# A change to a kernel

A Trainium2 kernel in raw Bass. Each change is traced through the code before it is run; then its result is given, and at the end why.

## The inputs

From the reference program:

~~~python
D_MODEL = 1024
BATCH = 1
SEQ = 1024
DEPTH = 1
MIX_WIDTH = D_MODEL
ATTN_HEADS = 8
HEAD_DIM = 64
ATTN_WIDTH = ATTN_HEADS * HEAD_DIM
CONV_WIDTH = MIX_WIDTH - ATTN_WIDTH
CONV_KERNEL = 31
IN_COLS = 3 * ATTN_WIDTH + 2 * CONV_WIDTH
Q_BLOCK = 128
PEER_HEADS = 8
PEER_KEY_DIM = 128
PEER_HALF = PEER_KEY_DIM // 2
N_KEYS = 128
N_EXPERTS = N_KEYS * N_KEYS
PEER_TOPK = 16
PEER_CHUNK = 128
EPS = 1e-6
kernel_name = "hymba_sbattn_conformer_peer"
_drawn_inputs = setup_inputs
def setup_inputs(seed: int = 0) -> dict:
    key = jax.random.key(seed)
    ks = jax.random.split(key, 16)
    f32 = jnp.float32
    n = lambda k, shape, s: (jax.random.normal(k, shape, f32) * s)
    gain = lambda k, shape: 1.0 + 0.01 * jax.random.normal(k, shape, f32)
    return {
        "x": jax.random.normal(ks[0], (BATCH, SEQ, D_MODEL), f32),
        "norm_mix_g": gain(ks[1], (DEPTH, D_MODEL)),
        "w_in": n(ks[2], (DEPTH, D_MODEL, IN_COLS), D_MODEL ** -0.5),
        "q_norm_g": gain(ks[3], (DEPTH, HEAD_DIM)),
        "k_norm_g": gain(ks[4], (DEPTH, HEAD_DIM)),
        "attn_out_g": gain(ks[5], (DEPTH, ATTN_WIDTH)),
        "conv_w": n(ks[6], (DEPTH, CONV_KERNEL, CONV_WIDTH), CONV_KERNEL ** -0.5),
        "conv_b": n(ks[7], (DEPTH, CONV_WIDTH), 0.01),
        "conv_ln_g": gain(ks[8], (DEPTH, CONV_WIDTH)),
        "conv_ln_b": n(ks[9], (DEPTH, CONV_WIDTH), 0.01),
        "w_out": n(ks[10], (DEPTH, MIX_WIDTH, D_MODEL), MIX_WIDTH ** -0.5),
        "norm_ffn_g": gain(ks[11], (DEPTH, D_MODEL)),
        "peer_wq": n(ks[12], (DEPTH, D_MODEL, PEER_HEADS * PEER_KEY_DIM), D_MODEL ** -0.5),
        "peer_k1": n(ks[13], (DEPTH, PEER_HEADS, N_KEYS, PEER_HALF), PEER_HALF ** -0.5),
        "peer_k2": n(ks[14], (DEPTH, PEER_HEADS, N_KEYS, PEER_HALF), PEER_HALF ** -0.5),
        "peer_u": n(jax.random.fold_in(ks[15], 0), (DEPTH, N_EXPERTS, D_MODEL), D_MODEL ** -0.5),
        "peer_v": n(jax.random.fold_in(ks[15], 1), (DEPTH, N_EXPERTS, D_MODEL), PEER_HEADS ** -0.5),
    }
def setup_inputs(seed=0):
    import zlib
    import numpy as np
    out = dict(_drawn_inputs(seed))
    spreads = {}
    factors = {'norm_mix_g': 3.718,
     'q_norm_g': 6.516,
     'k_norm_g': 7.229,
     'attn_out_g': 23.767,
     'conv_b': 13.901,
     'conv_ln_g': 33.823,
     'conv_ln_b': 34.447,
     'norm_ffn_g': 21.361}
    for name, (base, spread) in spreads.items():
        noise = np.random.default_rng([zlib.crc32(name.encode()), seed]).standard_normal(out[name].shape)
        drawn = base * np.exp(spread * noise) if base else spread * noise
        out[name] = __import__('jax').numpy.asarray(drawn.astype(out[name].dtype))
    for name, factor in factors.items():
        out[name] = (out[name] * factor).astype(out[name].dtype)
    return out
~~~

## The kernel

This version passes the check below. Parts that the changes do not touch are left out, as marked.

~~~python
import numpy as np
import concourse.bass as bass
from concourse import mybir
F32 = mybir.dt.float32
BF16 = mybir.dt.bfloat16
I32 = mybir.dt.int32
U32 = mybir.dt.uint32
ALU = mybir.AluOpType
ACT = mybir.ActivationFunctionType
AXX = mybir.AxisListType.X
P = 128
SEQ, D = 1024, 1024
CHUNKS = SEQ // P
KT_D = D // P
HEADS, HD = 8, 64
AW = HEADS * HD
CW = D - AW
AB = AW // P
CB = CW // P
TAPS = 31
HALO = TAPS - 1
COLS = 3 * AW + 2 * CW
BANK = 512
PH, TOPK, NKEYS = 8, 16, 128
HALF = 64
ROWS = PH * TOPK
# ... lines 27 to 29 left out
RING = {"u": 6, "v": 7}
EARLY = 6 * TOPK
AHEAD = EARLY // TOPK
EARLY_RING = 8
# ... lines 34 to 71 stand in the diff
    return ROWS * c + e
def hold(eng, sem, value, passed):
    eng.wait_ge(sem, value)
    eng.sem_inc(passed, 1)
def later(i):
    return not isinstance(i, int) or i > 0
class Shared:
    pass
class Scratch:
    def __init__(self, queries, candidates, wide, top_v, top_i, best_v, best_i):
        self.queries, self.candidates, self.wide = queries, candidates, wide
        self.top_v, self.top_i, self.best_v, self.best_i = top_v, top_i, best_v, best_i
class Map:
    def __init__(self, nc, start):
        self.nc, self.at = nc, (start + 31) // 32 * 32
# ... lines 87 to 91 left out
def build(nc, x, norm_mix_g, w_in, q_norm_g, k_norm_g, attn_out_g, conv_w, conv_b, conv_ln_g,
# ... lines 93 to 106 left out
    qT = keep.tile("qT", [P, AB, P], F32)
    conv_in = keep.tile("conv_in", [P, CB, HALO + P], F32)
    acc = keep.tile("acc", [P, CB, P], F32)
    h_res = keep.tile("h_res", [P, D], F32)
# ... lines 111 to 114 left out
    experts = [keep.tile(f"experts{n}", [P, ROWS], I32) for n in range(2)]
    gates = [keep.tile(f"gates{n}", [P, ROWS], F32) for n in range(2)]
# ... lines 117 to 133 left out
    qT_spill = nc.dram_tensor("qT_spill", [CHUNKS, P, AW], F32, kind="Internal").ap()
    hT_spill = nc.dram_tensor("hT_spill", [P, CB, HALO + SEQ], F32, kind="Internal").ap()
    psum = nc.alloc_psum_tensor("psum", [P, 8, BANK], F32)
    S = Shared()
    S.ident = ident
    S.actT = actT
    S.keys_T = keys_T
    S.counting = counting
    S.h_res = h_res
    S.g_ffn = g_ffn
    S.hn_next = hn_next
    S.stat = stat
    S.gate_sum = gate_sum
    S.log_keep = log_keep
    S.relu_z = relu_z
    S.attT = actT
    S.experts = experts
    S.gates = gates
    S.dots = dots
    S.row_in = {kind: [nc.alloc_semaphore(f"{kind}_in{n}") for n in range(RING[kind])] for kind in "uv"}
    S.early_in = [nc.alloc_semaphore(f"early_in{n}") for n in range(EARLY_RING)]
    S.dotted = nc.alloc_semaphore("dotted")
    W = Scratch(log_keep[1][:, :].rearrange("p (h t) -> p h t", t=P), log_keep[0][:, 0:PH * CANDS],
                [r[:, :] for r in relu_z], top_v, top_i, best_v, best_i)
    S.q_in = nc.alloc_semaphore("q_in")
    S.c_in = nc.alloc_semaphore("c_in")
    S.wo_loaded = nc.alloc_semaphore("wo_loaded")
    S.tapped = nc.alloc_semaphore("tapped")
    S.conv_T = nc.alloc_semaphore("conv_T")
    S.bn_done = nc.alloc_semaphore("bn_done")
    S.ln_done = nc.alloc_semaphore("ln_done")
    S.ln_eps = nc.alloc_semaphore("ln_eps")
    S.ln_rooted = nc.alloc_semaphore("ln_rooted")
    S.ln_recip = nc.alloc_semaphore("ln_recip")
    S.cn_done = nc.alloc_semaphore("cn_done")
    S.cT_ready = nc.alloc_semaphore("cT_ready")
    S.swished = nc.alloc_semaphore("swished")
    S.z_ready = nc.alloc_semaphore("z_ready")
    S.abs_done = nc.alloc_semaphore("abs_done")
    S.exp_done = nc.alloc_semaphore("exp_done")
    S.ln_done1 = nc.alloc_semaphore("ln_done1")
    S.relu_done = nc.alloc_semaphore("relu_done")
    S.summed = nc.alloc_semaphore("summed")
    S.stick = nc.alloc_semaphore("stick")
    S.att_done = nc.alloc_semaphore("att_done")
    S.att_T = nc.alloc_semaphore("att_T")
    S.att_copied = nc.alloc_semaphore("att_copied")
    S.attended = nc.alloc_semaphore("attended")
    S.o_squared = nc.alloc_semaphore("o_squared")
    S.o_meaned = nc.alloc_semaphore("o_meaned")
    S.o_rooted = nc.alloc_semaphore("o_rooted")
    S.o_recip = nc.alloc_semaphore("o_recip")
    S.o_normed = nc.alloc_semaphore("o_normed")
    S.o_T = nc.alloc_semaphore("o_T")
    S.o_copied = nc.alloc_semaphore("o_copied")
    S.wq_loaded = nc.alloc_semaphore("wq_loaded")
    S.wq_first = nc.alloc_semaphore("wq_first")
    S.g_loaded = nc.alloc_semaphore("g_loaded")
    S.x_in = nc.alloc_semaphore("x_in")
    S.mixed = nc.alloc_semaphore("mixed")
    S.h_done = nc.alloc_semaphore("h_done")
    S.h_squared = nc.alloc_semaphore("h_squared")
    S.h_meaned = nc.alloc_semaphore("h_meaned")
    S.h_rooted = nc.alloc_semaphore("h_rooted")
    S.h_recip = nc.alloc_semaphore("h_recip")
    S.h_normed = nc.alloc_semaphore("h_normed")
    S.h_T = nc.alloc_semaphore("h_T")
    S.h_copied = nc.alloc_semaphore("h_copied")
    S.queried = nc.alloc_semaphore("queried")
    S.queries_copied = nc.alloc_semaphore("queries_copied")
    S.scored = nc.alloc_semaphore("scored")
    S.top8 = nc.alloc_semaphore("top8")
    S.index8 = nc.alloc_semaphore("index8")
    S.replaced = nc.alloc_semaphore("replaced")
    S.top16 = nc.alloc_semaphore("top16")
    S.index16 = nc.alloc_semaphore("index16")
    S.top_floated = nc.alloc_semaphore("top_floated")
    S.cand_done = nc.alloc_semaphore("cand_done")
    S.best8 = nc.alloc_semaphore("best8")
    S.bindex8 = nc.alloc_semaphore("bindex8")
    S.breplaced = nc.alloc_semaphore("breplaced")
    S.best16 = nc.alloc_semaphore("best16")
    S.bindex16 = nc.alloc_semaphore("bindex16")
    S.split = nc.alloc_semaphore("split")
    S.split_i = nc.alloc_semaphore("split_i")
    S.split_t = nc.alloc_semaphore("split_t")
    S.split_j = nc.alloc_semaphore("split_j")
    S.matched = nc.alloc_semaphore("matched")
    S.picked = nc.alloc_semaphore("picked")
    S.folded = nc.alloc_semaphore("folded")
    S.looked = nc.alloc_semaphore("looked")
    S.experts_done = nc.alloc_semaphore("experts_done")
    S.g_shifted = nc.alloc_semaphore("g_shifted")
    S.g_exped = nc.alloc_semaphore("g_exped")
    S.g_summed = nc.alloc_semaphore("g_summed")
    S.g_recip = nc.alloc_semaphore("g_recip")
    S.gates_done = nc.alloc_semaphore("gates_done")
    S.taken = nc.alloc_semaphore("taken")
    S.row_added = nc.alloc_semaphore("row_added")
    S.weighted = nc.alloc_semaphore("weighted")
    S.dve_passed = nc.alloc_semaphore("dve_passed")
# ... lines 235 to 242 left out
def phase0(block, nc, S, base, psum, ident, ident_b, mask, kT, vals, keys_T, w_kept, wo_sb, wq_sb, actT, qT,
# ... lines 244 to 251 left out
    x_in = m.tile("x_in", [P, D], F32)
# ... lines 253 to 269 left out
    ln_stat = m.tile("first_ln_stat", [P, 8], F32)
    spare = vals[:, CHUNKS - 2:, :].rearrange("p c n -> p (c n)")
    wide = m.tile("first_wide", [P, SEQ], F32)[:, :]
    W = Scratch(spare.rearrange("p (h t) -> p h t", t=P), spare[:, 0:PH * CANDS], [wide, wide],
# ... lines 274 to 297 left out
    S.kT_copied, S.qT_stored, S.hT_stored = kT_copied, qT_stored, hT_stored
# ... lines 299 to 302 left out
    o_norm, cn = soft[:, 0:AW], soft[:, AW:]
# ... lines 304 to 308 left out
    def _(sp):
# ... lines 310 to 361 left out
        for n, landed in enumerate((S.wq_first, S.wq_loaded)):
            at = slice(n * BANK, (n + 1) * BANK)
# ... lines 364 to 400 left out
    def _(pe):
# ... lines 402 to 499 left out
        mix, transpose_h, query, score_keys = tensor_front(nc, pe, S, W, (z_ps, z_ps), w_kept, w_kept)
# ... lines 501 to 523 left out
            first_attend()
            transpose_keys()
        def turn_back():
# ... lines 527 to 534 stand in the diff
            score_keys(0, 2)
            score_keys(0, 3)
        transpose_x(0)
        chunk(0, inside_v=lambda: transpose_qk(0))
        first_scores()
# ... lines 540 to 547 stand in the diff
        query_first()
        project(2, G, 1)
        project(2, Q, 0)
# ... lines 551 to 559 left out
        for i in range(3, CHUNKS):
# ... lines 561 to 563 left out
    def _(act):
        def square_x(i):
# ... lines 566 to 569 left out
            nc.scalar.activation(xn[:, :], x_in[:, :], ACT.Square, accum_out=x_stat[:, 0:1]).then_inc(x_squared, 1)
# ... lines 571 to 664 left out
        square_h, root_h, copy_h, copy_queries, exp_gates = scalar_front(nc, act, S, W, (z_ps, z_ps))
# ... lines 666 to 719 left out
    def _(dve):
# ... lines 721 to 878 left out
        convolve_first(1, 28, TAPS)
        for i, lo in zip(range(4, CHUNKS), range(0, EARLY, EARLY // 4)):
# ... lines 881 to 886 left out
            norm_qk(i)
            scale_qk(i)
# ... lines 889 to 902 stand in the diff
            if m == total - 1:
                product.then_inc(S.mixed, 1)
    def transpose_h(f):
        pe.wait_ge(S.h_normed, f + 1)
        for k in range(KT_D):
# ... lines 908 to 914 stand in the diff
            if later(f):
                pe.wait_ge(S.wq_loaded, 32)
# ... lines 917 to 923 stand in the diff
            product = nc.tensor.matmul(z[0][:, h * P:(h + 1) * P], wq_sb[:, k, h * P:(h + 1) * P],
                                       S.actT[:, k, :], start=k == 0, stop=k == KT_D - 1)
            if m in (total // 2 - 1, total - 1):
                product.then_inc(S.queried, 1)
    def score_keys(f, pair):
        bank = z[1 - pair // 2]
        if pair < 2 and z[0] is not z[1]:
            pe.wait_ge(S.queries_copied, 2 * f + 1)
        else:
            pe.wait_ge(S.queries_copied, 2 * f + 2)
        if z[0] is z[1] and pair == 2:
            pe.wait_ge(S.replaced, KEY_HALVES * f + PH)
            pe.wait_ge(S.index8, KEY_HALVES * f + PH)
        for h in (2 * pair, 2 * pair + 1):
            for half in range(2):
                at, rows = half * BANK + h % 4 * NKEYS, slice(half * HALF, (half + 1) * HALF)
                last = nc.tensor.matmul(bank[:, at:at + NKEYS], W.queries[rows, h, :], S.keys_T[rows, h, :],
                                        start=True, stop=True)
        last.then_inc(S.scored, 1)
    return mix, transpose_h, query, score_keys
def scalar_front(nc, act, S, W, z):
    def square_h(f):
        act.wait_ge(S.h_done, f + 1)
        act.wait_ge(S.cT_ready, f + 1)
        if later(f):
            act.wait_ge(S.taken, f)
            act.wait_ge(S.h_meaned, f)
        nc.scalar.activation(S.hn_next[:, :], S.h_res[:, :], ACT.Square, accum_out=S.stat[:, 4:5]).then_inc(S.h_squared, 1)
# ... lines 952 to 963 left out
    def copy_queries(f, part):
        act.wait_ge(S.queried, 2 * f + part + 1)
        nc.scalar.activation(W.queries[:, 4 * part:4 * part + 4, :],
                             z[0][:, part * BANK:(part + 1) * BANK].rearrange("p (h t) -> p h t", t=P),
                             ACT.Copy).then_inc(S.queries_copied, 1)
# ... lines 969 to 972 left out
def vector_front(nc, dve, S, W, z, rows_through):
    def score(h, half):
        at = half * BANK + h % 4 * NKEYS
# ... lines 976 to 979 left out
    cand = W.candidates.rearrange("p (h c) -> p h c", c=CANDS)
# ... lines 981 to 1033 left out
    def add_candidates(f, n):
        if n == 0:
            dve.wait_ge(S.index16, KEY_HALVES * (f + 1))
            nc.vector.tensor_copy(spread(floated, [[1, PH], [ROWS, 2], [PH, TOPK]]),
                                  W.top_i[:, :, :, :]).then_inc(S.top_floated, 1)
            return
        dve.wait_ge(S.top16, KEY_HALVES * (f + 1))
        first, rows, cols, at = (0, FULL, TOPK, 0) if n == 1 else (FULL, TOPK - FULL, STUB, WIDE)
        nc.vector.tensor_tensor(
            spread(cand[:, 0, at:], [[CANDS, PH], [cols, rows], [1, cols]]),
            spread(W.top_v[:, 0, 0, first:], [[2 * TOPK, PH], [1, rows], [0, cols]]),
            spread(W.top_v[:, 0, 1, :], [[2 * TOPK, PH], [0, rows], [1, cols]]), ALU.add).then_inc(S.cand_done, 1)
# ... lines 1046 to 1122 left out
    def look_up(f, n):
        half, step = n // 4, n % 4
        if step == 0:
            match(f, half)
        elif step == 1:
            pick(f, half)
        elif step == 2:
            fold(f, half, 0)
            fold(f, half, 1)
        else:
            fold(f, half, 2)
            fold(f, half, 3)
# ... lines 1135 to 1151 left out
def phase1(block, nc, S, W, base, psum, ident, ident_b, mask, kT, vals, keys_T, w_kept, wo_sb, wq_sb, actT, qT,
# ... lines 1153 to 1156 left out
    slots = {"u": [w_kept[:, n, :] for n in range(RING["u"])],
# ... lines 1158 to 1161 left out
    ln_stat = small.tile("ln_stat", [P, 8], F32)
# ... lines 1163 to 1166 left out
    o_norm = S.log_keep[0][:, 0:AW]
    cn = S.hn_next[:, 0:CW]
    y_out = S.hn_next
    y_ps = psum[:, 0:2, :].rearrange("p b n -> p (b n)")
# ... lines 1171 to 1176 left out
    y_stored = sem("y_stored")
    TAP_OPS = TAPS * CB
    row_in, dotted = S.row_in, S.dotted
    gelued, diagonal, h_added, y_copied, half_added = (
        sem("gelued"), sem("diagonal"), sem("h_added"), sem("y_copied"), sem("half_added"))
    weighted, row_added = S.weighted, S.row_added
# ... lines 1183 to 1191 stand in the diff
    in_side = lambda c, e: row_of(c, e) in SIDE
    def pe_rows(n):
        return n + 1 - len([t for t in SIDE if t <= n])
    def slot(kind, n):
        return slots[kind][n % RING[kind]]
# ... lines 1197 to 1200 left out
        before = n - RING[kind]
# ... lines 1202 to 1204 left out
    def u_at(c, s):
        if c != FIRST:
            return s
# ... lines 1208 to 1220 stand in the diff
            return [h] if s and s % (2 * TOPK) == 0 and h < PH - 1 else []
        return [s // TOPK - 1] if s and s % TOPK == 0 else []
    def units_of(f):
# ... lines 1224 to 1232 left out
    def over_chunks(step):
        step(None, 0)
        for f in range(1, CHUNKS):
            step(f - 1, f)
# ... lines 1237 to 1260 stand in the diff
    @block.gpsimd
    def _(pool):
        def step(c, f):
# ... lines 1264 to 1274 stand in the diff
            before = slot_before(kind, n)
            if before >= 0 and kind == "u":
                hold(pool, dotted, before + 1, pool_passed)
            elif n == 0:
                hold(pool, S.kT_copied, CHUNKS, pool_passed)
            elif n == 3:
                hold(pool, S.hT_stored, 16 * CHUNKS, pool_passed)
            elif n == RING["v"] - 2:
                hold(pool, dotted, EARLY, pool_passed)
            elif n == RING["v"] - 1:
                hold(pool, S.qT_stored, 16 * CHUNKS, pool_passed)
            elif before >= 0 and before in SIDE:
                hold(pool, side_added, SIDE.index(before) + 1, pool_passed)
            elif before >= 0:
                hold(pool, row_added, pe_rows(before), pool_passed)
            nc.gpsimd.indirect_dma_start(
                slot(kind, n), None, peer_u[0] if kind == "u" else peer_v[0],
                bass.IndirectOffsetOnAxis(S.experts[c % 2][:, e:e + 1], 0)).then_inc(landed(kind, n)[0], 16)
# ... lines 1293 to 1298 left out
    def _(pe):
        mix, transpose_h, query, score_keys = tensor_front(nc, pe, S, W, (z_ps, w_ps), wo_sb, wq_sb)
        def scores(f, a, u):
            lo_key, hi_key = bounds(f, u)
            z = z_of(f, a, u)
            if a == 0:
                pe.wait_ge(S.q_in, 16 * f)
# ... lines 1306 to 1340 left out
        def transpose_conv(f):
            pe.wait_ge(S.tapped, TAP_OPS * (f + 1))
            pe.wait_ge(S.stick, UNITS * (f + 1))
# ... lines 1344 to 1352 left out
        def transpose_o(f):
            pe.wait_ge(S.o_normed, f + 1)
            pe.wait_ge(S.att_copied, UNITS * (f + 1))
# ... lines 1356 to 1358 left out
        def add_h(c, j):
            pe.wait_ge(S.h_done, c + 1)
            nc.tensor.matmul(y_ps[:, j * BANK:(j + 1) * BANK], ident[:, :],
                             S.h_res[:, j * BANK:(j + 1) * BANK], start=False, stop=False).then_inc(h_added, 1)
        def add_row(c, e):
            n = row_of(c, e)
            pe.wait_ge(diagonal, pe_rows(n))
            pe.wait_ge(*landed("v", n))
            is_last = e == ROWS - 1
            for j in range(2):
                if e == 0 and later(c):
                    pe.wait_ge(y_copied, 2 * (c - 1) + j + 1)
                last = nc.tensor.matmul(y_ps[:, j * BANK:(j + 1) * BANK], diag[:, e % DIAGS, :],
                                        slot("v", n)[:, j * BANK:(j + 1) * BANK], start=e == 0,
                                        stop=is_last)
                if e == ROWS - 1 and j == 0:
# ... lines 1375 to 1419 stand in the diff
        for e in range(ROWS - LAG, ROWS):
            if not in_side(TAIL, e):
                add_row(TAIL, e)
    @block.scalar
    def _(act):
        square_h, root_h, copy_h, copy_queries, exp_gates = scalar_front(nc, act, S, W, (z_ps, w_ps))
        def soften(f, a, u):
            lo, hi = bounds(f, u)
            z, l, r = z_of(f, a, u), S.log_keep[a % 2][:, lo:hi], S.relu_z[a % 2][:, lo:hi]
            done = UNITS * f + 2 * a + u + 1
            act.wait_ge(S.z_ready, done)
            if a >= 2:
                act.wait_ge(S.att_T, UNITS * f + 2 * (a - 1))
                act.wait_ge(S.stick, UNITS * f + 2 * (a - 1))
# ... lines 1434 to 1442 left out
        def weigh(f, a, u):
            lo, hi = bounds(f, u)
            act.wait_ge(S.stick, UNITS * f + 2 * a + u + 1)
            r = S.relu_z[a % 2][:, lo:hi]
            nc.scalar.activation(r, r, ACT.Exp).then_inc(S.att_done, counts(f))
        def copy_weights(f, a, u):
            lo, hi = bounds(f, u)
            if u == 0 or f < 4:
                act.wait_ge(S.attended, HEADS * f + a)
# ... lines 1452 to 1475 left out
        def root_ln(f):
# ... lines 1477 to 1479 left out
            nc.scalar.activation(ln_stat[:, 3:4], ln_stat[:, 2:3], ACT.Sqrt).then_inc(S.ln_rooted, 1)
        def swish(f):
            act.wait_ge(S.cT_ready, f + 1)
            if later(f):
                act.wait_ge(S.queried, 2 * f)
# ... lines 1485 to 1487 left out
        def gelu(c, w):
            act.wait_ge(dotted, ROWS * c + TOPK * (w + 1))
# ... lines 1490 to 1493 left out
        def spread_weight(c, e):
            n = row_of(c, e)
            act.wait_ge(weighted, PH * c + e // TOPK + 1)
            if n >= DIAGS:
                act.wait_ge(row_added, pe_rows(n - DIAGS))
            nc.scalar.activation(diag[:, e % DIAGS, :], ident[:, :], ACT.Copy,
                                 scale=weights[:, e:e + 1]).then_inc(diagonal, 1)
        def copy_y(c):
            act.wait_ge(S.taken, c + 2)
            for j in range(2):
                at = slice(j * BANK, (j + 1) * BANK)
                if j == 0:
                    act.wait_ge(half_added, c + 1)
                else:
# ... lines 1508 to 1565 stand in the diff
        for h in range(AHEAD):
# ... lines 1567 to 1573 stand in the diff
    def _(dve):
        (add_residual, mean_h, norm_h, search_keys, add_candidates, search_candidates, shift_gates,
         split_positions, look_up, number_experts, finish_gates) = vector_front(nc, dve, S, W, (z_ps, w_ps), pe_rows)
        def accumulate(f, a, u):
            lo, hi = bounds(f, u)
            l, r, done = S.log_keep[a % 2], S.relu_z[a % 2], UNITS * f + 2 * a + u + 1
# ... lines 1580 to 1586 left out
            nc.vector.tensor_tensor_scan(l[:, back], l[:, back], r[:, back], carry, ALU.add, ALU.add).then_inc(S.summed, counts(f))
            dve.wait_ge(S.summed, done)
            nc.vector.tensor_tensor(r[:, lo:hi], z_of(f, a, u), l[:, lo:hi], ALU.subtract).then_inc(S.stick, counts(f))
        def mean_o(f):
# ... lines 1591 to 1593 left out
            nc.vector.tensor_scalar(S.stat[:, 1:2], S.stat[:, 0:1], 1.0 / AW, EPS, ALU.mult, ALU.add).then_inc(S.o_meaned, 1)
        def norm_o(f):
# ... lines 1596 to 1600 left out
            nc.vector.tensor_scalar(o_norm, o_ps, S.stat[:, 3:4], None, ALU.mult).then_inc(S.o_normed, 1)
        def convolve(f, t):
            if t == 0:
                dve.wait_ge(S.c_in, 16 * f)
                if later(f):
                    dve.wait_ge(S.conv_T, f)
            else:
                dve.wait_ge(S.tapped, TAP_OPS * f + t * CB)
            for c in range(CB):
                if t == 0:
                    nc.vector.tensor_scalar(acc[:, c, :], conv_in[:, c, 0:P], taps[:, c, 0:1],
                                            b_conv[:, c:c + 1], ALU.mult, ALU.add).then_inc(S.tapped, 1)
                else:
                    nc.vector.scalar_tensor_tensor(out=acc[:, c, :], in0=conv_in[:, c, t:t + P],
                                                   scalar=taps[:, c, t:t + 1], in1=acc[:, c, :],
                                                   op0=ALU.mult, op1=ALU.add).then_inc(S.tapped, 1)
        def ln_stats(f):
# ... lines 1618 to 1621 left out
            if later(f):
                hold(dve, S.cn_done, f, S.dve_passed)
            hold(dve, S.bn_done, f + 1, S.dve_passed)
            nc.vector.bn_aggr(ln_stat[:, 0:2], bn[:, :]).then_inc(S.ln_done, 1)
            dve.wait_ge(S.ln_done, f + 1)
            if later(f):
                dve.wait_ge(S.ln_rooted, f)
            nc.vector.tensor_scalar(ln_stat[:, 2:3], ln_stat[:, 1:2], 1.0, EPS, ALU.mult, ALU.add).then_inc(S.ln_eps, 1)
        def ln_scale(f):
            dve.wait_ge(S.ln_rooted, f + 1)
            nc.vector.reciprocal(ln_stat[:, 4:5], ln_stat[:, 3:4]).then_inc(S.ln_recip, 1)
            dve.wait_ge(S.ln_recip, f + 1)
# ... lines 1634 to 1639 stand in the diff
        def hn_go_live(c):
            dve.wait_ge(S.h_normed, c + 1)
            if later(c):
                dve.wait_ge(dotted, ROWS * c)
            nc.vector.tensor_copy(hn, S.hn_next[:, :]).then_inc(S.taken, 1)
        def dot_row(c, e):
            if e == 0:
                dve.wait_ge(S.taken, c + 1)
            if e % TOPK == 0 and later(c):
                dve.wait_ge(gelued, PH * (c - 1) + e // TOPK + 1)
            n = row_of(c, e)
            dve.wait_ge(*landed("u", n))
            row = slot("u", n)
            nc.vector.tensor_tensor_reduce(out=row, in0=row, in1=hn,
                                           scale=1.0, scalar=0.0, op0=ALU.mult, op1=ALU.add,
                                           accum_out=dots[:, e:e + 1]).then_inc(dotted, 1)
        def weigh_rows(c, h):
# ... lines 1657 to 1659 left out
            if later(c):
                dve.wait_ge(diagonal, pe_rows(row_of(c - 1, (h + 1) * TOPK) - 1))
            at = slice(h * TOPK, (h + 1) * TOPK)
            nc.vector.tensor_tensor(weights[:, at], geld[:, at], S.gates[c % 2][:, at], ALU.mult).then_inc(weighted, 1)
        def add_row_aside(n):
            at = SIDE[n]
            e, row = at % ROWS, slot("v", at)
# ... lines 1667 to 1679 stand in the diff
                if j == 0:
# ... lines 1681 to 1694 stand in the diff
                elif f >= 4:
# ... lines 1696 to 1753 stand in the diff
                        weigh_rows(c - 1, PH - 1)
# ... lines 1755 to 1763 stand in the diff
            weigh_rows(FIRST, h)
        over_chunks(step)
        weigh_rows(CHUNKS - 1, PH - 1)
        for n in range(FIRST_SIDES, len(SIDE)):
            add_row_aside(n)
# ... lines 1769 to 1771 left out
def kernel(**inputs):
# ... lines 1773 to 1776 left out
    for name in _INS:
        a = np.ascontiguousarray(inputs[name])
        arrays[f"in_{name}"] = a
        args.append(nc.dram_tensor(f"in_{name}", a.shape, mybir.dt.from_np(a.dtype), kind="ExternalInput").ap())
    args.append(nc.dram_tensor("out_0", [1, SEQ, D], F32, kind="ExternalOutput").ap())
# ... lines 1782 to 1784 left out
~~~

## The check

Each version is built for the chip and then run in the instruction-level simulator with its race detector on. The run must end, and the outputs must be finite and agree with the reference within bounds. A version can fail by a data race, a semaphore race, a deadlock, NaN or inf, wrong values, a read of memory that it has not written, or a refusal by the build. The simulator fills memory that was never written with NaN and refuses most reads of bytes that still belong to an earlier tile.

## Change 1, to the kernel above

~~~diff
--- before.py
+++ after.py
@@ -34,38 +34,52 @@
 LAG = 20
 SLOTS = ROWS
 DIAGS = 8
-SPREAD = TOPK + 1
-ADD_H = (LAG + 4, LAG + 8)
+BUILD = 3
+FIRST_ROWS = 80
+LAGS = {0: 4, 1: ROWS - FIRST_ROWS, 2: 28}
 FULL, STUB = 4, 4
 WIDE = FULL * TOPK
 CANDS = WIDE + (TOPK - FULL) * STUB
-ATT0, ATT_STEP = 0, 5
 ATT_SOFT, ATT_SUM, ATT_EXP = 2, 4, 5
 ATT_T0, ATT_T1, ATT_USE = 6, 7, 8
-ATT_END = ATT0 + ATT_STEP * (HEADS - 1) + ATT_USE
 UNITS = 2 * HEADS
 LEAD = 7
 OWN_TAPS = 8
-CONV_T, LN_STAT, LN_SCALE, CONV_BACK = (ATT_END + n for n in (-1, 0, 2, 3))
-O_MEAN, O_NORM, O_T = (ATT_END + n for n in (1, 2, 3))
-MIX, MIX_SLOTS = ATT_END + 6, 16
-H_ADD, H_MEAN, H_NORM, H_T = (MIX + MIX_SLOTS + n for n in (0, 1, 3, 4))
-QUERY, QUERY_SLOTS = H_T + 2, 18
-QUERIED = (QUERY + QUERY_SLOTS // 2 + 1, QUERY + QUERY_SLOTS + 1)
-SCORE = (QUERIED[0] + 1, QUERIED[0] + 2, QUERIED[1] + 1, QUERIED[1] + 2)
-SEARCH = tuple(SCORE[1] + 1 + 2 * n for n in range(5)) + tuple(SCORE[3] + 1 + 2 * n for n in range(5))
-CAND = SEARCH[-1] + 1
-BEST = tuple(CAND + 3 + n for n in range(10))
-SHIFT, SPLIT, LOOK = BEST[-1] + 1, BEST[-1] + 1, BEST[-1] + 2
 LOOKS = 8
-EXPERTS = LOOK + LOOKS
-GATES = EXPERTS + 1
-FRONT_SLOTS = GATES + 1
+MIX_STEPS, QUERY_STEPS = 16, 18
 EARLY_TAPS = range(TAPS - OWN_TAPS)
-TAP_SLOTS = ([ATT_END + 5 + n * (SEARCH[0] - ATT_END - 5) // len(EARLY_TAPS) for n in EARLY_TAPS]
-             + [ATT0 + ATT_SUM + 2 + ATT_STEP * n for n in range(OWN_TAPS)])
+class Plan:
+    def __init__(self, att_step, mix_slots, query_slots, search_step, per_best):
+        self.step = att_step
+        self.att_end = end = att_step * (HEADS - 1) + ATT_USE
+        self.conv_t, self.ln_stat, self.ln_scale, self.conv_back = (end + n for n in (-1, 0, 2, 3))
+        self.o_mean, self.o_norm, self.o_t = (end + n for n in (1, 2, 3))
+        self.mix, self.mix_slots = end + 6, mix_slots
+        self.h_add, self.h_mean, self.h_norm, self.h_t = (self.mix + mix_slots + n for n in (0, 1, 3, 4))
+        self.query, self.query_slots = self.h_t + 2, query_slots
+        self.queried = (self.query + (query_slots + 1) // 2 + 1, self.query + query_slots + 1)
+        self.score = (self.queried[0] + 1, self.queried[0] + 2, self.queried[1] + 1, self.queried[1] + 2)
+        first = self.score[1] + 1
+        second = max(self.score[3] + 1, first + (5 if search_step == 1 else 1))
+        self.search = tuple(first + search_step * n for n in range(5)) + tuple(second + search_step * n for n in range(5))
+        self.cand = self.search[-1] + 1
+        self.best = tuple(self.cand + 3 + n // per_best for n in range(10))
+        self.shift = self.split = self.best[-1] + 1
+        self.look = self.split + 1
+        self.experts = self.look + LOOKS
+        self.gates = self.experts + 1
+        self.slots = self.gates + 1
+        self.tap_slots = ([end + 5 + n * (first - end - 5) // len(EARLY_TAPS) for n in EARLY_TAPS]
+                          + [ATT_SUM + 2 + att_step * n for n in range(OWN_TAPS)])
+        assert len(self.tap_slots) == TAPS and self.tap_slots[-1] < self.conv_t
+SHORT, LONG = Plan(3, 8, 9, 1, 2), Plan(5, 16, 18, 2, 1)
+FIRST_SLOTS = SHORT.slots
+assert LONG.slots <= SLOTS
+def plan(f):
+    return SHORT if f == 1 else LONG
+def slots_of(c):
+    return FIRST_SLOTS if c == 0 else SLOTS
 KEY_HALVES = 2 * PH
-assert len(TAP_SLOTS) == TAPS and TAP_SLOTS[-1] < CONV_T and FRONT_SLOTS <= SLOTS
 def spread(view, dims):
     return bass.AP(view.tensor, view.offset, [list(view.ap[0])] + [list(d) for d in dims])
 def row_of(c, e):
@@ -527,8 +541,8 @@
             first_transpose_o()
             first_transpose_conv()
         def query_first():
-            for n in range(QUERY_SLOTS):
-                query(0, n)
+            for n in range(QUERY_STEPS):
+                query(0, n, QUERY_STEPS)
             score_keys(0, 0)
             score_keys(0, 1)
         def score_first():
@@ -540,8 +554,8 @@
         chunk(1, after_g=first_transpose_weights, after_q=attend_first, after_k=turn_back,
               inside_v=first_transpose_conv_back)
         transpose_qk(1)
-        for n in range(MIX_SLOTS):
-            mix(0, n)
+        for n in range(MIX_STEPS):
+            mix(0, n, MIX_STEPS)
         project(2, A)
         transpose_h(0)
         project(2, G, 0)
@@ -889,14 +903,14 @@
             if i == 5:
                 finish_gates(0)
 def tensor_front(nc, pe, S, W, z, wo_sb, wq_sb):
-    def mix(f, n):
+    def mix(f, n, steps):
         if n == 0:
             pe.wait_ge(S.stick, UNITS * (f + 1))
             pe.wait_ge(S.o_copied, AB * (f + 1))
             pe.wait_ge(S.swished, CB * (f + 1))
             pe.wait_ge(S.wo_loaded, 32 if later(f) else 16)
         total = 2 * KT_D
-        for m in range(total * n // MIX_SLOTS, total * (n + 1) // MIX_SLOTS):
+        for m in range(total * n // steps, total * (n + 1) // steps):
             j, k = m // KT_D, m % KT_D
             product = nc.tensor.matmul(z[0][:, j * BANK:(j + 1) * BANK], S.actT[:, k, :],
                                        wo_sb[:, k, j * BANK:(j + 1) * BANK], start=k == 0, stop=k == KT_D - 1)
@@ -908,7 +922,7 @@
             last = nc.tensor.transpose(z[1][:, k * P:(k + 1) * P], S.hn_next[:, k * P:(k + 1) * P], S.ident[:, :])
             if k % 4 == 3:
                 last.then_inc(S.h_T, 1)
-    def query(f, n):
+    def query(f, n, steps):
         if n == 0:
             pe.wait_ge(S.h_copied, 2 * (f + 1))
             pe.wait_ge(S.h_done, f + 1)
@@ -917,7 +931,7 @@
             else:
                 pe.wait_ge(S.wq_first, 16)
         total = PH * KT_D
-        for m in range(total * n // QUERY_SLOTS, total * (n + 1) // QUERY_SLOTS):
+        for m in range(total * n // steps, total * (n + 1) // steps):
             h, k = m // KT_D, m % KT_D
             if f == 0 and m == total // 2:
                 pe.wait_ge(S.wq_loaded, 16)
@@ -1183,9 +1197,21 @@
     pool_passed = sem("pool_passed")
     side_added = sem("side_added")
     FIRST, TAIL = 0, CHUNKS - 1
-    CAUGHT = ROWS - LAG
-    first_at = {4 + e * (SLOTS - 5) // CAUGHT: e for e in range(CAUGHT)}
-    SIDE = ([row_of(FIRST, e) for e in range(CAUGHT) if e % 3 == 2]
+    def lag(c):
+        return LAGS[c] if c in LAGS else LAG
+    STARTS = [sum(slots_of(n) for n in range(c)) for c in range(CHUNKS + 1)]
+    v_slot = []
+    for c in range(CHUNKS):
+        begin, end = STARTS[c] + lag(c), STARTS[c + 1] + lag(c + 1)
+        v_slot += [begin + e * (end - begin) // ROWS for e in range(ROWS)]
+    v_slot[0:ROWS] = [4 + e * (STARTS[1] - 5) // FIRST_ROWS for e in range(FIRST_ROWS)] + [
+        STARTS[1] + n for n in range(ROWS - FIRST_ROWS)]
+    assert v_slot == sorted(v_slot)
+    v_rows, diagonals = {}, {}
+    for n, at in enumerate(v_slot):
+        v_rows.setdefault(at, []).append(divmod(n, ROWS))
+        diagonals.setdefault(max(at - BUILD, 0), []).append(divmod(n, ROWS))
+    SIDE = ([row_of(FIRST, e) for e in range(FIRST_ROWS) if e % 6 == 5]
             + [row_of(TAIL, e) for e in range(ROWS - LAG, ROWS) if e % 3 == 0])
     FIRST_SIDES = len([n for n in SIDE if n < ROWS])
     y_side = w_kept[:, KT_D - 2, :]
@@ -1208,13 +1234,9 @@
         e = EARLY + s // 2
         return e if s % 2 == 0 and e < ROWS else None
     def v_at(c, s):
-        if c == FIRST:
-            return (FIRST, first_at[s]) if s in first_at else None
-        return (c, s - LAG) if s >= LAG else (c - 1, s - LAG + ROWS)
-    def diagonal_at(c, s):
-        if c == FIRST and s < SLOTS - LAG + SPREAD:
-            return (FIRST, first_at[s + LAG - SPREAD]) if s + LAG - SPREAD in first_at else None
-        return (c, s - SPREAD) if s >= SPREAD else (c - 1, s - SPREAD + ROWS)
+        return v_rows.get(STARTS[c] + s, [])
+    def diagonals_at(c, s):
+        return diagonals.get(STARTS[c] + s, [])
     def heads_ended(c, s):
         if c == FIRST:
             h = AHEAD + s // (2 * TOPK) - 1
@@ -1237,24 +1259,29 @@
         step(CHUNKS - 1, None)
     @block.sync
     def _(sp):
-        def load_front(f):
-            if later(f):
-                if f > 1:
-                    sp.wait_ge(S.z_ready, UNITS * f)
-                    sp.dma_start(qT[:, :, :].rearrange("p b t -> p (b t)"),
-                                 qT_spill[f]).then_inc(S.q_in, 16)
-                    sp.wait_ge(S.tapped, TAP_OPS * f)
-                    sp.dma_start(conv_in[:, :, :], hT_spill[:, :, f * P:f * P + HALO + P]).then_inc(S.c_in, 16)
-                sp.wait_ge(h_added, 2 * f)
-                sp.dma_start(S.h_res[:, :], x[0, f * P:(f + 1) * P, :]).then_inc(S.x_in, 16)
+        def load_queries(f):
+            sp.wait_ge(S.z_ready, UNITS * f)
+            sp.dma_start(qT[:, :, :].rearrange("p b t -> p (b t)"), qT_spill[f]).then_inc(S.q_in, 16)
+            sp.wait_ge(S.tapped, TAP_OPS * f)
+            sp.dma_start(conv_in[:, :, :], hT_spill[:, :, f * P:f * P + HALO + P]).then_inc(S.c_in, 16)
+        def load_residual(f):
+            sp.wait_ge(h_added, 2 * f)
+            sp.dma_start(S.h_res[:, :], x[0, f * P:(f + 1) * P, :]).then_inc(S.x_in, 16)
         def store(c):
             sp.wait_ge(y_copied, 2 * (c + 1))
-            sp.dma_start(out[0, c * P:(c + 1) * P, :], y_out[:, :]).then_inc(y_stored, 16)
+            sp.dma_start(out[0, c * P:(c + 1) * P, :], (y_side if c == FIRST else y_out)[:, :]).then_inc(y_stored, 16)
         def step(c, f):
+            if c is None:
+                return
+            late_rows = lag(c) > LAG + TOPK
+            if late_rows and f is not None and f + 1 < CHUNKS:
+                load_queries(f + 1)
+            if later(c):
+                store(c - 1)
             if f is not None:
-                load_front(f)
-            if c is not None and later(c):
-                store(c - 1)
+                load_residual(f)
+                if not late_rows and f + 1 < CHUNKS:
+                    load_queries(f + 1)
         over_chunks(step)
         store(CHUNKS - 1)
         sp.wait_ge(y_stored, 16 * CHUNKS)
@@ -1264,11 +1291,11 @@
             if c is None:
                 return
             hold(pool, S.experts_done, c + 1, pool_passed)
-            for s in range(SLOTS):
-                u, v = u_at(c, s), v_at(c, s)
+            for s in range(slots_of(c)):
+                u = u_at(c, s)
                 if u is not None:
                     gather("u", c, u)
-                if v is not None:
+                for v in v_at(c, s):
                     gather("v", *v)
         def gather(kind, c, e):
             n = row_of(c, e)
@@ -1375,45 +1402,47 @@
                     last.then_inc(half_added, 1)
             last.then_inc(row_added, 1)
         def front(f, s):
-            two = f >= 4
+            two, at_slot = f >= 4, plan(f)
             for piece, at in ((lambda a: scores(f, a, 0 if two else 1), 0),
                               (lambda a: scores(f, a, 1) if two else None, 1),
                               (lambda a: transpose_weights(f, a, 0 if two else 1), ATT_T0),
                               (lambda a: transpose_weights(f, a, 1) if two else None, ATT_T1),
                               (lambda a: attend(f, a), ATT_USE)):
-                a, after = divmod(s - ATT0 - at, ATT_STEP)
+                a, after = divmod(s - at, at_slot.step)
                 if 0 <= a < HEADS and after == 0:
                     piece(a)
-            if s == CONV_T:
+            if s == at_slot.conv_t:
                 transpose_conv(f)
-            if s == O_T:
+            if s == at_slot.o_t:
                 transpose_o(f)
-            if s == CONV_BACK:
+            if s == at_slot.conv_back:
                 transpose_conv_back(f)
-            if MIX <= s < MIX + MIX_SLOTS:
-                mix(f, s - MIX)
-            if s == H_T:
+            if at_slot.mix <= s < at_slot.mix + at_slot.mix_slots:
+                mix(f, s - at_slot.mix, at_slot.mix_slots)
+            if s == at_slot.h_t:
                 transpose_h(f)
-            if QUERY <= s < QUERY + QUERY_SLOTS:
-                query(f, s - QUERY)
-            if s in SCORE:
-                score_keys(f, SCORE.index(s))
+            if at_slot.query <= s < at_slot.query + at_slot.query_slots:
+                query(f, s - at_slot.query, at_slot.query_slots)
+            if s in at_slot.score:
+                score_keys(f, at_slot.score.index(s))
         def front_slot(f, s):
             if f is None:
                 return
-            if s + LEAD < SLOTS:
+            slots = slots_of(f - 1)
+            if s + LEAD < slots:
                 if later(f):
                     front(f, s + LEAD)
             elif f + 1 < CHUNKS:
-                front(f + 1, s + LEAD - SLOTS)
+                front(f + 1, s + LEAD - slots)
         def step(c, f):
-            for s in range(SLOTS):
+            for s in range(SLOTS if c is None else slots_of(c)):
                 if c is not None:
-                    v = v_at(c, s)
-                    if v is not None and not in_side(*v):
-                        add_row(*v)
-                    if s in ADD_H:
-                        add_h(c, ADD_H.index(s))
+                    for v in v_at(c, s):
+                        if not in_side(*v):
+                            add_row(*v)
+                    for j in range(2):
+                        if s == lag(c) + 2 + 2 * j:
+                            add_h(c, j)
                 front_slot(f, s)
         pe.wait_ge(S.kT_copied, CHUNKS)
         over_chunks(step)
@@ -1508,58 +1537,60 @@
                     act.wait_ge(row_added, pe_rows(ROWS * (c + 1) - 1))
                 nc.scalar.activation(y_out[:, at], y_ps[:, at], ACT.Copy).then_inc(y_copied, 1)
         def front(f, s):
-            two = f >= 4
+            two, at_slot = f >= 4, plan(f)
             for piece, at in ((lambda a: weigh(f, a, 0 if two else 1), ATT_EXP),
                               (lambda a: weigh(f, a, 1) if two else None, ATT_EXP + 1),
                               (lambda a: copy_weights(f, a, 0 if two else 1), ATT_T0),
                               (lambda a: copy_weights(f, a, 1) if two else None, ATT_T1),
                               (lambda a: soften(f, a, 0 if two else 1), ATT_SOFT),
                               (lambda a: soften(f, a, 1) if two else None, ATT_SOFT + 1)):
-                a, after = divmod(s - ATT0 - at, ATT_STEP)
+                a, after = divmod(s - at, at_slot.step)
                 if 0 <= a < HEADS and after == 0:
                     piece(a)
-            if s == ATT_END:
+            if s == at_slot.att_end:
                 square_o(f)
-            if s == O_MEAN:
+            if s == at_slot.o_mean:
                 root_o(f)
-            if s == LN_STAT + 1:
+            if s == at_slot.ln_stat + 1:
                 root_ln(f)
-            if s == O_T:
+            if s == at_slot.o_t:
                 copy_o(f)
-            if s == CONV_BACK:
+            if s == at_slot.conv_back:
                 swish(f)
-            if s == H_ADD:
+            if s == at_slot.h_add:
                 square_h(f)
-            if s == H_MEAN:
+            if s == at_slot.h_mean:
                 root_h(f)
-            if s == H_T:
+            if s == at_slot.h_t:
                 copy_h(f)
-            if s in QUERIED:
-                copy_queries(f, QUERIED.index(s))
-            if s == SHIFT:
+            if s in at_slot.queried:
+                copy_queries(f, at_slot.queried.index(s))
+            if s == at_slot.shift:
                 exp_gates(f)
         def front_slot(f, s):
             if f is None:
                 return
-            if s + LEAD < SLOTS:
+            slots = slots_of(f - 1)
+            if s + LEAD < slots:
                 if later(f):
                     front(f, s + LEAD)
             elif f + 1 < CHUNKS:
-                front(f + 1, s + LEAD - SLOTS)
+                front(f + 1, s + LEAD - slots)
         def step(c, f):
-            for s in range(SLOTS):
+            slots = SLOTS if c is None else slots_of(c)
+            for s in range(slots):
                 if c is not None:
                     if s == 0 and later(c):
                         gelu(c - 1, PH - 1)
                     for w in heads_ended(c, s):
                         gelu(c, w)
-                    if s == LAG and c > FIRST + 1:
+                    if s == lag(c) and c > FIRST + 1:
                         copy_y(c - 1)
-                    d = diagonal_at(c, s)
-                    if d is not None and not in_side(*d):
-                        spread_weight(*d)
-                attends = f is not None and later(f) and s % TOPK == 0 and s + LEAD < ATT_END
-                attends_next = f is not None and f + 1 < CHUNKS and s == SLOTS - LEAD + 1
+                    for d in diagonals_at(c, s):
+                        if not in_side(*d):
+                            spread_weight(*d)
+                attends = f is not None and later(f) and s % TOPK == 0 and s + LEAD < plan(f).att_end
+                attends_next = f is not None and f + 1 < CHUNKS and s == slots - LEAD + 1
                 if attends or attends_next:
                     nc.scalar.preload_act_table_set("natural_log_exp_and_others")
                 front_slot(f, s)
@@ -1567,7 +1598,7 @@
             gelu(FIRST, h)
         over_chunks(step)
         gelu(CHUNKS - 1, PH - 1)
-        for e in range(ROWS - SPREAD, ROWS):
+        for e in range(ROWS - (LAG - BUILD), ROWS):
             if not in_side(TAIL, e):
                 spread_weight(TAIL, e)
     @block.vector
@@ -1634,6 +1665,7 @@
             if later(f):
                 dve.wait_ge(S.taken, f)
                 dve.wait_ge(S.h_T, 2 * f)
+            if f > 2:
                 dve.wait_ge(y_stored, 16 * (f - 1))
             nc.vector.tensor_scalar(cn, z_bank[0], ln_stat[:, 0:1], ln_stat[:, 4:5],
                                     ALU.subtract, ALU.mult).then_inc(S.cn_done, 1)
@@ -1667,13 +1699,14 @@
             dve.wait_ge(*landed("v", at))
             if n:
                 dve.wait_ge(side_added, n)
+            if n == FIRST_SIDES:
+                dve.wait_ge(y_stored, 16)
             if n in (0, FIRST_SIDES):
                 nc.vector.tensor_scalar(y_side, row, weights[:, e:e + 1], None, ALU.mult).then_inc(side_added, 1)
             else:
                 nc.vector.scalar_tensor_tensor(out=y_side, in0=row, scalar=weights[:, e:e + 1],
                                                in1=y_side, op0=ALU.mult, op1=ALU.add).then_inc(side_added, 1)
         def end_first_y():
-            dve.wait_ge(S.taken, FIRST + 2)
             dve.wait_ge(side_added, FIRST_SIDES)
             for j in range(2):
                 at = slice(j * BANK, (j + 1) * BANK)
@@ -1681,14 +1714,15 @@
                     dve.wait_ge(half_added, FIRST + 1)
                 else:
                     dve.wait_ge(row_added, pe_rows(ROWS - 1))
-                nc.vector.tensor_tensor(y_out[:, at], y_ps[:, at], y_side[:, at], ALU.add).then_inc(y_copied, 1)
+                nc.vector.tensor_tensor(y_side[:, at], y_ps[:, at], y_side[:, at], ALU.add).then_inc(y_copied, 1)
         def end_y():
             dve.wait_ge(row_added, pe_rows(CHUNKS * ROWS - 1))
             dve.wait_ge(side_added, len(SIDE))
             dve.wait_ge(y_stored, 16 * (CHUNKS - 1))
             nc.vector.tensor_tensor(y_out[:, :], y_ps, y_side, ALU.add).then_inc(y_copied, 2)
         def front(f, s):
-            a, after = divmod(s - ATT0 - ATT_SUM, ATT_STEP)
+            at_slot = plan(f)
+            a, after = divmod(s - ATT_SUM, at_slot.step)
             if 0 <= a < HEADS and after < 2:
                 if f < 4 and after == 0:
                     accumulate(f, a, 1)
@@ -1696,58 +1730,59 @@
                     accumulate(f, a, after)
             if f > 1:
                 for t in range(TAPS - OWN_TAPS, TAPS):
-                    if s == TAP_SLOTS[t]:
+                    if s == at_slot.tap_slots[t]:
                         convolve(f, t)
             if f < CHUNKS - 1:
                 for t in EARLY_TAPS:
-                    if s == TAP_SLOTS[t]:
+                    if s == at_slot.tap_slots[t]:
                         convolve(f + 1, t)
-            if s == O_MEAN:
+            if s == at_slot.o_mean:
                 mean_o(f)
-            if s == O_NORM:
+            if s == at_slot.o_norm:
                 norm_o(f)
-            if s == LN_STAT:
+            if s == at_slot.ln_stat:
                 ln_stats(f)
-            if s == LN_SCALE:
+            if s == at_slot.ln_scale:
                 ln_scale(f)
-            if s == H_ADD:
+            if s == at_slot.h_add:
                 add_residual(f)
-            if s == H_MEAN:
+            if s == at_slot.h_mean:
                 mean_h(f)
-            if s == H_NORM:
+            if s == at_slot.h_norm:
                 norm_h(f)
             for n in range(10):
-                if s == SEARCH[n]:
+                if s == at_slot.search[n]:
                     search_keys(f, 2 * (n % 5) + n // 5)
-            if CAND <= s < CAND + 3:
-                add_candidates(f, s - CAND)
+            if at_slot.cand <= s < at_slot.cand + 3:
+                add_candidates(f, s - at_slot.cand)
             for n in range(10):
-                if s == BEST[n]:
+                if s == at_slot.best[n]:
                     search_candidates(f, n)
-            if s == SHIFT:
+            if s == at_slot.shift:
                 shift_gates(f)
-            if s == SPLIT:
+            if s == at_slot.split:
                 split_positions(f)
-            if LOOK <= s < LOOK + LOOKS:
-                look_up(f, s - LOOK)
-            if s == EXPERTS:
+            if at_slot.look <= s < at_slot.look + LOOKS:
+                look_up(f, s - at_slot.look)
+            if s == at_slot.experts:
                 number_experts(f)
-            if s == GATES:
+            if s == at_slot.gates:
                 finish_gates(f)
         def front_slot(f, s):
             if f is None:
                 return
-            if s + LEAD < SLOTS:
+            slots = slots_of(f - 1)
+            if s + LEAD < slots:
                 if later(f):
                     front(f, s + LEAD)
             elif f + 1 < CHUNKS:
-                front(f + 1, s + LEAD - SLOTS)
+                front(f + 1, s + LEAD - slots)
         def step(c, f):
             if c is not None and later(c):
                 hn_go_live(c)
-            for s in range(SLOTS):
+            for s in range(SLOTS if c is None else slots_of(c)):
                 if c is not None:
-                    u, v = u_at(c, s), v_at(c, s)
+                    u = u_at(c, s)
                     if u is not None:
                         dot_row(c, u)
                     if s == 1 and later(c):
@@ -1755,9 +1790,11 @@
                     if s:
                         for h in heads_ended(c, s - 1):
                             weigh_rows(c, h)
-                    if c == FIRST and v is not None and in_side(*v):
-                        add_row_aside(SIDE.index(row_of(*v)))
-                    if c == FIRST + 1 and s == LAG:
+                    if c == FIRST:
+                        for v in v_at(c, s):
+                            if in_side(*v):
+                                add_row_aside(SIDE.index(row_of(*v)))
+                    if c == FIRST + 1 and s == lag(c):
                         end_first_y()
                 front_slot(f, s)
         for h in range(AHEAD):
~~~

### Trace

1. The hunks in order.
 - Constants: `SPREAD` and `ADD_H` go, and the global slot names give way to `Plan`; `SHORT` serves f=1, `LONG` the rest. Step 0 has `SHORT.slots` slots.
 - `mix`/`query` take a `steps` count (z_ps, `queried`, `mixed`).
 - `v_slot`, `v_rows`, `diagonals`, `SIDE` are rebuilt; `v_at`, `diagonals_at` return lists.
 - SP: `load_front` splits into `load_queries` (qT, conv_in) and `load_residual` (h_res); `store(0)` reads `y_side`.
 - Pool, PE, ACT and DVE use per-chunk slots and `lag(c)`.
 - `ln_scale` drops the `y_stored` wait for f ≤ 2; `add_row_aside` gains one; `end_first_y` writes `y_side` and drops `taken`.

2. `Plan` by hand.
 - `SHORT`: att_end 3·7+8=29, conv_t 28, mix 35..42, h_add 43, h_t 47, query 49..57, queried (55,59), score (56,57,60,61), search 58..62 and 63..67, cand 68, best 71..75, split 76, look 77..84, experts 85, gates 86, slots 87.
 - Its last own tap is 6+21=27 < 28, and there are 23+8=31 taps.
 - `LONG`: att_end 43, mix 49, query 71..88, score (82,83,91,92), search 84..92 and 93..101, gates 125, slots 126 ≤ 128. The asserts hold.

3. Does every front slot still run once? In `step(None, 0)`, `slots_of(-1)` is 128, so s=121..127 run `front(1, 0..6)`. Step 0 with s=0..79 runs 7..86, and s=80..86 runs `front(2, 0..6)`. Step 1 goes on at 7. Nothing is skipped.

4. Do `mix` and `query` still signal? `mix` over 8 steps issues two products each. `query` over 9 steps: n=4 covers m=28..34, so m=31 raises `queried` at slot 53, before the copy at 55; n=8 ends at 64, before 59. Phase 0 passes 16 and 18. All products are issued.

5. Row slots: STARTS are 0, 87, 215, 343, and so on.
 - Chunk 0: e=0 at 4, e=79 at 4+80=84, then e=80..127 at 87..134.
 - Chunk 1: 135 to 135+107=242, some slots holding two rows.
 - Chunk 2: 243 to 362. Later chunks have one row per slot; chunk 7 starts at 875, so e=108 is at 983, where the final PE loop starts (`ROWS - LAG`).
 - The final diagonal loop begins at 111, and 875+111-3=983. No gap or duplicate.

6. Can a diagonal be asked for before its weight?
 - Heads 0..5 of chunk 0 are weighted before the loop. Head 6 is weighted after s=32; its row 96 is at slot 103, diagonal at step 1 s=13. Head 7 is weighted at step 1 s=1, diagonal from s=29.
 - Chunk 1 row 112: slot 135+94=229, diagonal 226, step 2 s=11, after s=1.
 - Chunk 2 row 112: slot 348, diagonal 345, step 3 s=2, after `weigh_rows` at s=1; its `gelu` is at ACT s=0.
 - Chunk 2 head 6: row 96 at 333, diagonal s=115, against `gelu` at 112 and weighing at 113. No cycle.

7. Are eight `diag` tiles enough with two rows in some slots? `spread_weight` waits `row_added, pe_rows(n - DIAGS)`. Eight rows span at least six slots and the lead is three, so the awaited row stands earlier in PE order. The wait also covers the overwrite.

8. Weights reuse: chunk 0 diagonals now last until step 1 s=44, while `weigh_rows(1, 0)` runs at s=17. It waits `diagonal` through row 15, long made. Head 5 is rewritten at s=97. Ordered by that wait.

9. y_ps across chunks.
 - Chunk 0 row 127 is at step 1 s=47. DVE `end_first_y` runs at s=48 and waits `half_added` and `row_added`. 127%6=1, so row 127 is a PE row and does raise both.
 - Chunk 1 row 0, also s=48, waits `y_copied` 1 and 2.
 - Chunk 1 ends at step 2 s=27; `copy_y(1)` is at s=28 and chunk 2 starts there, waiting 3 and 4.
 - `add_h` comes at lag+2 and lag+4, after row 0 started the bank: step 0 s=6,8; step 1 s=50,52; step 2 s=30,32.
 - The Trainium skill (PSUM page) makes a shared bank used by two engines at once an error; these semaphores separate them.

10. Side rows: e=5,11,..,77, thirteen of them, all at slots below 87, so DVE in step 0 meets each. Pool's later reuse waits `side_added` by index. The u ring uses `w_kept` rows 0..5, `y_side` row 6. No overlap.

11. Does SP order deadlock?
 - Step (0,1): `load_residual(1)` waits `h_added` 2 (PE s=8); h_add for f=1 is at s=36. Then `load_queries(2)` waits `z_ready` 32, met by scores(1,7) at slot 21, and `tapped` 248 from phase 0. DVE needs conv_in for chunk 2 at slot 34.
 - Step (1,2): lag 48 > 36, so `load_queries(3)` is first, waiting scores(2) and the own taps (slot 41, s=34). DVE wants it at slot 48, s=41. Then `store(0)` after s=48, then `load_residual(2)` after s=52, while add_residual(2) is at s=58.
 - Step (2,3): `store(1)` at s=28, residual after s=32, queries before s=41. Step (6,7) loads no chunk 8.
 Each wait is met from earlier slots.

12. hn_next with the dropped `y_stored` wait. cn(2) writes it in step 1, and chunk 0 no longer goes through it: `store(0)` reads `y_side`. The first y there is `copy_y(1)`, after `taken` 3. cn(3) waits `y_stored` 32, which needs both stores in full. `end_first_y` no longer needs `taken`.

13. Can `y_stored, 16` at `n == FIRST_SIDES` be met by `store(1)` increments while `store(0)` is reading? A DMA posts its 16 in parts, as the Trainium skill's DMA page states. DVE has by then passed `y_stored` 96 in cn(7); store(2) cannot start before DVE's `hn_go_live(3)`, which follows the wait for 32. So store(0) is certainly done when `y_side` is rewritten.

14. The tighter attention of f=1: scores(a+2) now share slot 3a+6 with transpose_weights(a) and are issued first. soften(a) waits `att_T` for head a-2, issued at PE slot 3a, before ACT 3a+2; weigh(a) follows the DVE sum at 3a+4; copy_weights(a) at 3a+6 waits attend(a-1) at 3a+5. The lines inside `scores` and `z_of` are left out; printed `stick` waits come from earlier slots.

15. experts[0] for f=2 is rewritten at step 1 s=117, while chunk 0 gathers run to s=47. The waits inside `number_experts` are left out. Before that slot, PE has added row 127, and DVE's `end_first_y` at s=48 waited on it, so those gathers had landed. This closes on printed lines. Chunk 1 gathers end at step 2 s=27, whose completion orders through later diagonals and `weigh_rows(2, 7)` or the unseen wait.

16. Forecast: no printed line leads to a fault. The riskiest new access is the store of `y_side` beside its reuse for the tail; `dve.wait_ge(y_stored, 16)` after the waits in `ln_scale` closes it. The remaining doubt is the unseen `scores` waits under the three-slot step. A pass is expected.

Verdict before the run: it passes the check (chance of passing: 77 in 100).

### Result

The version passed the check. It also gave the right result on a Trainium2 chip.

## Why change 1 passed

A near version deadlocked:

~~~text
DeadlockException: Deadlock detected!
simulate(): machine quiescent with 5 timeline(s) still parked — deadlock:
  Core 0: DVE waits for SP, SP waits for PE, PE waits for PL, PL waits for DVE.
  Core 0: DVE is stuck at I-24353 (EventSemaphore, just before kernel.py:1637): c_in (Sem123) is 32 and must be >= 48. SP I-2785 (DMACopy, kernel.py:1269) would add 16, but comes 3 instructions after I-2779, where SP is stuck; 4 more instructions would add to it.
[cut]
~~~

From that version to this one:

~~~diff
--- before.py
+++ after.py
@@ -1260,22 +1260,27 @@
     @block.sync
     def _(sp):
-        def load_front(f):
-            if later(f):
-                if f > 1:
-                    sp.wait_ge(S.z_ready, UNITS * f)
-                    sp.dma_start(qT[:, :, :].rearrange("p b t -> p (b t)"),
-                                 qT_spill[f]).then_inc(S.q_in, 16)
-                    sp.wait_ge(S.tapped, TAP_OPS * f)
-                    sp.dma_start(conv_in[:, :, :], hT_spill[:, :, f * P:f * P + HALO + P]).then_inc(S.c_in, 16)
-                sp.wait_ge(h_added, 2 * f)
-                sp.dma_start(S.h_res[:, :], x[0, f * P:(f + 1) * P, :]).then_inc(S.x_in, 16)
+        def load_queries(f):
+            sp.wait_ge(S.z_ready, UNITS * f)
+            sp.dma_start(qT[:, :, :].rearrange("p b t -> p (b t)"), qT_spill[f]).then_inc(S.q_in, 16)
+            sp.wait_ge(S.tapped, TAP_OPS * f)
+            sp.dma_start(conv_in[:, :, :], hT_spill[:, :, f * P:f * P + HALO + P]).then_inc(S.c_in, 16)
+        def load_residual(f):
+            sp.wait_ge(h_added, 2 * f)
+            sp.dma_start(S.h_res[:, :], x[0, f * P:(f + 1) * P, :]).then_inc(S.x_in, 16)
         def store(c):
             sp.wait_ge(y_copied, 2 * (c + 1))
             sp.dma_start(out[0, c * P:(c + 1) * P, :], (y_side if c == FIRST else y_out)[:, :]).then_inc(y_stored, 16)
         def step(c, f):
+            if c is None:
+                return
+            late_rows = lag(c) > LAG + TOPK
+            if late_rows and f is not None and f + 1 < CHUNKS:
+                load_queries(f + 1)
+            if later(c):
+                store(c - 1)
             if f is not None:
-                load_front(f)
-            if c is not None and later(c):
-                store(c - 1)
+                load_residual(f)
+                if not late_rows and f + 1 < CHUNKS:
+                    load_queries(f + 1)
         over_chunks(step)
         store(CHUNKS - 1)
~~~

It could most easily have broken in SP's order in step (1, 2), where `lag(1)` is 48. `convolve(3, 0)` on DVE stands at slot 48, s=41, and waits `c_in` 48. `h_added` 4 comes only from PE at s=50 and 52.

The near version's `load_front(2)` puts `sp.wait_ge(h_added, 2 * f)` ahead of the next call's load of `conv_in` for chunk 3. Its message fits: `c_in` is 32 of 48, and I-2785 lies three instructions past I-2779. Those are likely the store of chunk 0, the qT load and the `conv_in` load, with SP stuck likely at the residual load.

The rest of the cycle is likely this. DVE has issued dot 41 of chunk 1. Pool's u gather at s=48 reuses the slot of row 42 (`RING` 6) and waits `dotted`. So the v gather of chunk 1's row 0 is not issued, PE stops at s=48, and `add_h` is never reached.

This version's `if late_rows and f is not None and f + 1 < CHUNKS:` issues `load_queries(3)` first. Its needs are met by s=28 (scores) and s=34 (own taps), before s=41. The rule, that a queue stopped at a wait issues nothing after it, is shown by the message.

The trace in hindsight. The forecast was right, and step 11 decided it: `load_queries(3)` first, before `store(0)` and `load_residual(2)`.

Step 15 is false in "weigh_rows(2, 7)": that call runs in step 3 at s=1, after `experts[1]` is rewritten in step 2 at s=117. `convolve(4, 0)` at step 2 s=41 does come before that and orders it. It waits `c_in` 64, which SP issues after `h_added` 6, which PE raises after chunk 1's row 127.

Step 14 left the waits inside `scores`, and step 15 those inside `number_experts`, to left-out lines; step 11 took `tapped` 248 from phase 0, partly left out. The run settles these for this version.

To carry over. When work is moved later in a slot schedule, check every in-order queue for a wait on that work standing ahead of a load another engine needs at an earlier slot, and follow the ring reuse that closes the cycle.
